# A change to a kernel

A Trainium2 kernel in raw Bass. Each change is traced through the code before it is run; then its result is given, and at the end why.

## The inputs

From the reference program:

~~~python
D_MODEL = 1024
BATCH = 1
SEQ = 512
DEPTH = 2
N_MIXERS = 2
N_NSA_LAYERS = (DEPTH + N_MIXERS - 1) // N_MIXERS
N_DIFF_LAYERS = DEPTH // N_MIXERS
REL_BUCKETS = 32
REL_MAX_DIST = 128
N_BIAS_MAPS = 16
NSA_HEADS = 16
NSA_GROUPS = 4
NSA_HPG = NSA_HEADS // NSA_GROUPS
NSA_HEAD_DIM = D_MODEL // NSA_HEADS
NSA_WIDTH = NSA_HEADS * NSA_HEAD_DIM
NSA_KV = NSA_GROUPS * NSA_HEAD_DIM
CMP_BLOCK = 32
CMP_STRIDE = 16
CMP_HIDDEN = 2 * NSA_HEAD_DIM
SEL_BLOCK = 64
SEL_TOPK = 8
WINDOW = 512
NSA_QBLOCK = 64
NSA_SPLIT_SIZES = [NSA_WIDTH] + [NSA_KV] * 6 + [3 * NSA_HEADS, NSA_WIDTH]
NSA_IN = sum(NSA_SPLIT_SIZES)
DIFF_HEADS = 8
DIFF_HALF = D_MODEL // (2 * DIFF_HEADS)
DIFF_VDIM = 2 * DIFF_HALF
DIFF_WIDTH = DIFF_HEADS * DIFF_VDIM
DIFF_IN = 4 * DIFF_WIDTH
DIFF_QBLOCK = 128
NEG = -1e30
BIG = 1e9
EPS = 1e-6
GRID_W = 64
NA_WIN_ROWS = 8
NA_WIN_COLS = 16
NA_HEADS = 16
NA_HEAD_DIM = D_MODEL // NA_HEADS
MLA_HEADS = 16
MLA_Q_RANK = 384
MLA_KV_RANK = 256
MLA_NOPE = 64
def setup_inputs(seed=0):
    out = dict(first_inputs(seed))
    for name, value in second_inputs(seed + 1).items():
        if name != "x":
            out[name + "_2"] = value
    return out
def setup_inputs(seed=0):
    import zlib
    import numpy as np
    out = dict(_drawn_inputs(seed))
    spreads = {}
    factors = {'diff_lambda_k1': 3.055,
     'diff_lambda_k2': 2.743,
     'norm_g_2': 6.584,
     'na_rpb_2': 8.0,
     'mla_q_norm_2': 8.0,
     'mla_kv_norm_2': 8.0,
     'ple_norm_2': 115.894}
    for name, (base, spread) in spreads.items():
        noise = np.random.default_rng([zlib.crc32(name.encode()), seed]).standard_normal(out[name].shape)
        drawn = base * np.exp(spread * noise) if base else spread * noise
        out[name] = __import__('jax').numpy.asarray(drawn.astype(out[name].dtype))
    for name, factor in factors.items():
        out[name] = (out[name] * factor).astype(out[name].dtype)
    return out
~~~

## The kernel

This version passes the check below. Parts that the changes do not touch are left out, as marked.

~~~python
from contextlib import ExitStack
import numpy as np
import concourse.bass as bass
from concourse import mybir
F32 = mybir.dt.float32
F32R = mybir.dt.float32r
ALU = mybir.AluOpType
ACT = mybir.ActivationFunctionType
AX = mybir.AxisListType.X
P = 128
D = 1024
T = 512
NT = T // P
KC = D // P
# ... lines 15 to 17 left out
MASKED = -1e30
BUCKETS = 32
HEADS = 16
DIFF_HEADS = 8
LAMBDA_INIT = 0.8 - 0.6 * float(np.exp(-0.3))
SPAN = 1024
STRIP = 896
CMP = 31
GRID_W = 64
RPB_ROW = 31
Q_RANK, KV_RANK = 384, 256
ROPE = 32
PLE = 256
GATES = 3 * HEADS
RUNS = {}
N_UNITS = 0
N_BLOCKS = 0
def _run(name, blocks, nks, width, mode, k0=0, parts=None):
    global N_UNITS, N_BLOCKS
    taker = "act" if name.endswith(("_z", "gate", "cmp0", "cmp1", "proj")) else "dve"
    parts = parts or blocks
    RUNS[name] = dict(name=name, blocks=blocks, nks=nks, width=width, mode=mode, k0=k0, parts=parts,
                      unit=N_UNITS, block=N_BLOCKS, taker=taker,
                      taken=sum(4 * r["parts"] for r in RUNS.values() if r["taker"] == taker),
                      others=sum(4 * r["parts"] for r in RUNS.values() if r["taker"] != taker))
    N_UNITS += blocks * len(nks)
    N_BLOCKS += parts
# ... lines 45 to 60 left out
_run("na_q", 2, (4, 4), 512, "features")
_run("na_k", 2, (4, 4), 512, "features")
_run("na_out", 2, (4, 4), 512, "tokens")
# ... lines 64 to 75 stand in the diff
GAINS = ["pre0", "post0", "pre1", "post1", "na", "ple0", "mla", "latent", "ple1", "final"]
def _program(nc, A, out):
    with ExitStack() as ctx:
        def sb(name, cols, dt=F32):
            return ctx.enter_context(nc.sbuf_tensor(name, [P, cols], dt))
        def sem(name):
            return ctx.enter_context(nc.semaphore(name))
        x = sb("x", NT * D)
        U_AT = (nc.sbuf_base + 31) // 32 * 32
# ... lines 85 to 91 stand in the diff
        half_exp = sb("half_exp", 1)
        neg_max = sb("neg_max", 4 * NT)
        row_sum = sb("row_sum", 4 * NT)
        inv = sb("inv", 4 * NT)
        zero = sb("zero", 1)
        neg_lam = sb("neg_lam", 4)
        gate = sb("gate", NT * 48)
# ... lines 99 to 105 stand in the diff
            NTH.append(NTH[BEFORE[n]] + 1)
        RING_AT = (nc.sbuf_base + 31) // 32 * 32
        sb("ring_place", SLOTS * 2 * UNIT)
        def ring(name, slot, part, cols, dt):
            return nc.alloc_sbuf_tensor_at(f"{name}{slot}", [P, cols], dt, offset=RING_AT + 4 * (2 * slot + part) * UNIT)
# ... lines 111 to 122 left out
        split = nc.alloc_sbuf_tensor_at("split", [P, 6 * KC * T], F32R, offset=ARENA_AT)
        x_scratch = nc.dram_tensor("x_scratch", (T, D), F32, kind="Internal").ap()
        psum = ctx.enter_context(nc.psum_tensor("psum", [P, 8, 512], F32))
        def bank(n, width=512):
            return psum[:, n, 0:width]
        def at(off, width=512, lo=0, hi=P):
            return arena[lo:hi, bass.ds(off, width)] if not isinstance(off, int) else arena[lo:hi, off:off + width]
        QT, KT, V, Z = 0, 4096, 8192, 12288
        TAIL = 16384
        w_loaded = [sem(f"w_loaded{b}") for b in range(SLOTS)]
        w_high, w_ready = sem("w_high"), sem("w_ready")
        w_used = sem("w_used")
        bank_done = sem("bank_done")
        bank_free = {"act": sem("bank_free_act"), "dve": sem("bank_free_dve")}
        x_in, const_in = [sem(f"x_in{t}") for t in range(NT)], sem("const_in")
        gain_in = [sem("gain_in0"), sem("gain_in1")]
        out_written = sem("out_written")
        dve_step, act_step, pool_step, pe_step = sem("dve_step"), sem("act_step"), sem("pool_step"), sem("pe_step")
        own = {"dve": [dve_step, 0], "act": [act_step, 0], "pool": [pool_step, 0], "pe": [pe_step, 0]}
        def done(who, ins):
            own[who][1] += 1
            ins.then_inc(own[who][0], 1)
        def settle(who, eng):
            eng.wait_ge(own[who][0], own[who][1])
        split_hi = sem("split_hi")
# ... lines 148 to 153 stand in the diff
                self.name, self.list, self.steps, self.branches = name, steps, len(steps), branches
                self.groups, self.last, self.shift = self.steps // (2 * branches), last, shift
                self.low_out, self.out_sum = sem(f"{name}_low_out"), sem(f"{name}_out_sum")
                self.gate_step, self.gated = sem(f"{name}_gate_step"), sem(f"{name}_gated")
                self.scored, self.taken, self.exp = sem(f"{name}_scored"), sem(f"{name}_taken"), sem(f"{name}_exp")
                self.inv, self.p = sem(f"{name}_inv"), sem(f"{name}_p")
                self.turned, self.high, self.low = sem(f"{name}_turned"), sem(f"{name}_high"), sem(f"{name}_low")
                self.pv, self.out = sem(f"{name}_pv"), sem(f"{name}_out")
                self.strip = [sem(f"{name}_strip0"), sem(f"{name}_strip1")]
            def group(self, g):
                return self.list[2 * self.branches * g][:2]
            def groups_until(self, u):
                return 1 + max(g for g in range(self.groups) if self.group(g)[0] <= u)
        def causal_steps(pairs):
            return [(u, h, 2 * h + r, tuple(range(2 * h + r + 1))) for u in range(pairs) for h in range(2) for r in range(2)]
        def full_steps(pairs):
            return [(2 * v + w, h, 2 * h + r, tuple(range(NT))) for v in range(pairs // 2) for h in range(2)
                    for w in range(2) for r in range(2)]
# ... lines 172 to 176 left out
        diff_scaled = sem("diff_scaled")
        head_sum = sem("head_sum")
        head_square, head_mean, head_root = sem("head_square"), sem("head_mean"), sem("head_root")
        head_scaled, head_turned, head_out = sem("head_scaled"), sem("head_turned"), sem("head_out")
# ... lines 181 to 187 stand in the diff
            s = i % 4
            home = w_free[SLOT[RUNS[f.name + "_out"]["unit"] + 2]]
            if f is na_flow:
                return home[:, s * T + m * 2 * P:s * T + m * 2 * P + n]
            return home[:, s * 2 * T + m * T:s * 2 * T + m * T + n]
# ... lines 193 to 198 stand in the diff
        def pt_pair(buf, d, m, first, second):
            c = (d % 2) * 4 * T + m * T
            if first is None:
                return buf[:, c + 2 * T + second * P:c + 2 * T + (second + 1) * P]
            if second is None:
                return buf[:, c + first * P:c + (first + 1) * P]
            c += first * P
            return bass.AP(buf[:].tensor, buf[:, c:c + 1].offset, [buf[:].ap[0], [2 * T + (second - first) * P, 2], [1, P]])
# ... lines 207 to 257 left out
        def split_high(act, n, part=0, parts=1):
            b = SLOT[n]
            act.wait_ge(w_loaded[b], 16 * (NTH[n] + 1))
            c = piece(part, parts)
            high = nc.scalar.activation(w_hi[b][:, c], w_raw[b][:, c], ACT.Copy)
            if part + 1 == parts:
                high.then_inc(w_high, 1)
        def split_low(pool, n, part=None, parts=4):
            b = SLOT[n]
            pool.wait_ge(w_high, n + 1)
            c = slice(0, UNIT) if part is None else piece(part, parts)
            low = nc.gpsimd.tensor_tensor(w_lo[b][:, c], w_raw[b][:, c], w_hi[b][:, c].bitcast(F32), ALU.subtract)
            if part in (None, parts - 1):
                low.then_inc(w_ready, 1)
# ... lines 272 to 278 left out
        LATENT_HI, LATENT_LO, LXN, CQ = 0, 4096, 8192, 20992
        WIDE_FROM = {"ple0_proj": (PHI, PLO), "ple1_proj": (PHI, PLO), "mla_k": (LATENT_HI, LATENT_LO), "mla_v": (LATENT_HI, LATENT_LO)}
        def products(pe, run, i, a, j, banks=4, gated_by=None, between=None, base=0, chunks=None):
# ... lines 282 to 285 left out
            for k in chunks or range(nk):
# ... lines 287 to 290 left out
                for wl, ul in ((0, 1), (1, 0), (0, 0)):
# ... lines 292 to 303 left out
                    else:
                        lhs, rhs = uu[:, at_u + j * P:at_u + (j + 1) * P], ww[:, c:c + min(w, 512)]
                        dst = bank(j, min(w, 512))
                    mm = nc.tensor.matmul(dst, lhs, rhs, start=(a == 0 and k == 0 and (wl, ul) == (0, 1)),
                                          stop=(a + 1 == u and k + 1 == nk and (wl, ul) == (0, 0)))
            return mm
        def project_tensor(pe, name, banks=4, gated_by=None, only=None, between=None, begun=False, base=0):
            run = RUNS[name]
            u = len(run["nks"])
            for i in only or range(run["parts"]):
                for a in range(1 if begun else 0, u):
                    pe.wait_ge(w_ready, run["unit"] + (0 if run["parts"] > run["blocks"] else u * i) + a + 1)
                    for j in range(banks):
                        if a == 0:
                            wait_bank(pe, run, i, j)
                        mm = products(pe, run, i, a, j, banks, gated_by,
                                      between.get((i, a, j)) if between else None, base=base)
                        if a + 1 == u:
                            mm.then_inc(bank_done, 4 // banks)
                    if a + 1 < u:
                        mm.then_inc(w_used, 1)
        def gated_half(pe, f):
            run = RUNS[f.name + "_out"]
            pe.wait_ge(w_ready, run["unit"] + 2)
            for j, chunks, last in ((0, (0, 1, 2), False), (1, (0, 1, 2), False), (0, (3,), True), (1, (3,), True),
                                    (2, None, True), (3, None, True)):
                mm = products(pe, run, 0, 1, j, gated_by=f, chunks=chunks)
                if last:
                    mm.then_inc(bank_done, 1)
        def begin_last(pe, f):
            run = RUNS[f.last]
            pe.wait_ge(w_ready, run["unit"] + 3)
            for j in range(NT):
                mm = products(pe, run, 1, 0, j, base=4)
# ... lines 338 to 355 stand in the diff
            for i in range(run["blocks"]):
                for a in range(len(run["nks"])):
                    if not (ends and i == run["blocks"] - 1 and a == len(run["nks"]) - 1):
                        split_low(pool, next_unit(run, i, a))
        def project_scalar(act, name, take=None, banks=4, halves=False, only=None, split_at=None):
            run = RUNS[name]
            wide = run["parts"] > run["blocks"]
            for i in only or range(run["parts"]):
                for a in range(len(run["nks"])):
                    if a + 1 == len(run["nks"]) and take:
                        for j in range(banks):
                            act.wait_ge(bank_done, 4 * (run["block"] + i) + (j + 1 if banks == 4 else 4))
                            if halves:
                                take(i, j).then_inc(split_hi, 1)
# ... lines 370 to 384 left out
        def project_vector(dve, name, take, banks=4, halves=False, only=None):
            run = RUNS[name]
            for i in only or range(run["parts"]):
                for j in range(banks):
                    dve.wait_ge(bank_done, 4 * (run["block"] + i) + (j + 1 if banks == 4 else 4))
                    take(i, j).then_inc(bank_free["dve"], 4 // banks if banks != 2 else 1 + 2 * j)
        def to_features(place, scale=1.0):
# ... lines 392 to 394 left out
        def to_tokens(place, row, width=512):
            def take(i, j):
                return nc.vector.tensor_scalar(at(place + j * row + i * 512, width), bank(j, width), 1.0, None, ALU.mult)
            return take
        def split_features_act(high, scale=1.0):
# ... lines 400 to 403 left out
        def split_features_dve(name, nth, high, low, scale=1.0):
# ... lines 405 to 540 left out
        def split_next(act, name, i, a):
            split_high(act, next_unit(RUNS[name], i, a))
        def split_next_low(pool, name, i, a):
            split_low(pool, next_unit(RUNS[name], i, a))
# ... lines 545 to 771 left out
            def low(i):
                n = keys(f, i)
                dve.wait_ge(f.high, i + 1)
                if i >= 4:
                    dve.wait_ge(f.pv, i // 2 - 1)
                c = pt_cols(i, 0, n)
                nc.vector.tensor_tensor(u_lo[:, c], bank(4 + i % 2, n), u_hi[:, c].bitcast(F32), ALU.subtract).then_inc(f.low, 1)
# ... lines 779 to 805 left out
            def high(i):
                n = keys(f, i)
                act.wait_ge(f.turned, i + 1)
                if i >= 4:
                    act.wait_ge(f.pv, i // 2 - 1)
                nc.scalar.activation(u_hi[:, pt_cols(i, 0, n)], bank(4 + i % 2, n), ACT.Copy).then_inc(f.high, 1)
# ... lines 812 to 872 left out
        QP_SLOT = SLOT[RUNS["mla_out"]["unit"] + 1]
        q_rope, k_rope = (w_hi[QP_SLOT], w_lo[QP_SLOT]), (spare_r[:, 0:T], spare_r[:, T:2 * T])
        N_PCT, N_VZ, N_CK, N_PC, N_REP, N_OUT = 16384, 18432, 20480, 20608, 20608, 22656
# ... lines 876 to 879 left out
        def sum_place(f, g, rows=slice(0, P)):
# ... lines 881 to 905 left out
        def value_place(f, d, m, kt):
            u = f.list[2 * d][0]
            if f is nsa_flow:
                v = 3 * KC * T + (kt * 8 + 4 * (1 - f.list[2 * d][4]) + 2 * (u // 4) + m) * P
            else:
                v = VH + (kt * HEADS + 2 * u + m) * P
            return split[:, v:v + P]
# ... lines 913 to 930 left out
        def pair_tensor(pe, f):
# ... lines 932 to 944 left out
            def rotary_scores(steps):
# ... lines 946 to 948 left out
                products = [(i, m, rotary_products(f, i, m)) for i in steps for m in range(2)]
                for nth in range(3):
                    for i, m, pairs in products:
                        mm = nc.tensor.matmul(score_place(f, i, m), *pairs[nth], start=False, stop=(nth == 2))
                        if nth == 2:
                            mm.then_inc(f.scored, 1)
            def turn(i):
# ... lines 956 to 958 left out
                for m in range(2):
# ... lines 960 to 964 left out
                    for kt in range(n // P):
                        tr = nc.tensor.transpose(psum[:, 4 + m, kt * P:(kt + 1) * P], p_map(f, i, m, n)[:, kt * P:(kt + 1) * P], ident[:])
                    tr.then_inc(f.turned, 1)
            def values(d, m):
                g, br = d // B, d % B
                u, h = f.list[2 * d][0], f.list[2 * d][1]
                pe.wait_ge(f.low, 4 * d + m + 3)
                if m == 0 and br == 0 and g >= 2:
                    pe.wait_ge(f.out_sum, 2 * g - 2)
                if f.last and m == 0 and g < 2:
                    pe.wait_ge(bank_free["dve"], last_taken(f, 2 + g))
                o = psum[:, 6 + g % 2, m * 2 * P:(m + 1) * 2 * P]
                few, more = (f.list[2 * d + r][3] for r in range(2))
                shared = [kt for kt in more if kt in few]
                order = shared + [kt for kt in few + more if kt not in shared]
                for kt in order:
# ... lines 981 to 987 stand in the diff
                if f is nsa_flow and br == 0:
                    j, kv = u % 4, 2 * (u // 4) + m
                    for place in (N_PC, N_PCT):
                        c = place + kv * T + 2 * h * P
                        mm = nc.tensor.matmul(o, split[:, N_VZ + (kv * 4 + j) * P:N_VZ + (kv * 4 + j + 1) * P],
                                              split[:, c:c + 2 * P], start=False, stop=False, skip_group_check=True)
                mm.then_inc(f.pv, 1)
# ... lines 995 to 1020 left out
        def pair_vector(dve, f):
            B = f.branches
            def score(i):
# ... lines 1024 to 1028 left out
                for m in range(2):
                    dve.wait_ge(f.scored, 2 * i + m + 1)
                    nc.vector.tensor_tensor_reduce(
                        out=p_map(f, i, m, n), in0=score_bank(i, m, n), in1=bias_of(f, i, m), scale=-1.0,
                        scalar=BIG, op0=ALU.add, op1=ALU.min, accum_out=stat_of(neg_max, i, m)).then_inc(f.taken, 1)
            def inverse(i):
                dve.wait_ge(f.exp, 2 * i + 2)
                nc.vector.reciprocal(stat_of(inv, i, 0, 2), stat_of(row_sum, i, 0, 2)).then_inc(f.inv, 1)
            def low(i):
# ... lines 1038 to 1044 stand in the diff
                if g >= 2:
                    dve.wait_ge(f.gated, g - 1)
                for m in range(2):
                    nc.vector.tensor_tensor(sum_place(f, g, slice(64 * m, 64 * m + 64)),
                                            psum[0:64, 6 + g % 2, m * 2 * P:(m + 1) * 2 * P],
# ... lines 1050 to 1060 stand in the diff
                if j >= 0 and j % (2 * B) == 0:
                    add_out(j // (2 * B))
                if 0 <= i - 2 < f.steps and not (f.last and i in (LAG + 1, LAG + 2)):
# ... lines 1064 to 1071 stand in the diff
                n = keys(f, i)
                for m in range(2):
# ... lines 1074 to 1082 stand in the diff
            if f is na_flow:
                used, count = consumed(BEFORE[RUNS["na_out"]["unit"] + 2])
                act.wait_ge(used, count)
                load_strips(act, f, 1)
            for i in range(f.steps + LAG + 4):
                if 0 <= i - 1 < f.steps:
# ... lines 1089 to 1094 stand in the diff
                    last_keys_high(act, f, 2)
                    high(0)
                    last_keys_high(act, f, 3)
# ... lines 1098 to 1108 left out
        def in_columns(part, u, h, n):
            o = split[:, part + u * T:part + (u + 1) * T]
            edge, _ = rotated(o)
# ... lines 1112 to 1117 left out
        def pair_pool(pool, f):
# ... lines 1119 to 1125 left out
            def gate_out(g):
# ... lines 1127 to 1129 left out
                nc.gpsimd.tensor_tensor(o, o, x[:, c:c + 2 * P], ALU.mult).then_inc(f.gate_step, 1)
# ... lines 1131 to 1138 left out
                for o_, hi_, lo_ in places:
                    ins = nc.gpsimd.tensor_tensor(lo_, o_, hi_.bitcast(F32), ALU.subtract)
                ins.then_inc(f.gated, 1)
            for i in range(2, f.steps + LAG + 5):
                if i - 2 < f.steps - (1 if f is na_flow else 0):
# ... lines 1144 to 1149 stand in the diff
                if j >= 0 and j % (2 * B) == 0:
                    gate_out(j // (2 * B))
# ... lines 1152 to 1154 left out
        N_KC, N_X, N_CONST, N_CB, N_HID, N_MX = 16384, 18432, 22400, 22656, 24704, 24704 + 248
# ... lines 1156 to 1158 left out
        lam_sum, lam_exp = sem("lam_sum"), sem("lam_exp")
        def setup_scalar(act):
            act.dma_start(ident[:], A["ident"]).then_inc(const_in, 16)
            load_gain(act, 0)
            act.dma_start(subln[:], A["subln"]).then_inc(const_in, 16)
            act.dma_start(at(LAMBDAS, 256), bass.AP(A["lambdas"].tensor, 0, [[0, P], [1, 256]])).then_inc(const_in, 16)
# ... lines 1165 to 1264 left out
        def compress_hidden_vector(dve):
# ... lines 1266 to 1273 left out
            for side in range(2):
                ins = nc.vector.tensor_tensor(hidden_of(side), bank(4 + side, PART), hidden_of(side), ALU.add)
# ... lines 1276 to 1519 left out
        def gate_vector(dve, c, nth):
            run = RUNS[f"ple{nth}_gate"]
            def take(i, j):
# ... lines 1523 to 1525 left out
                dst = x[:, j * D + i * 512:j * D + i * 512 + 512]
# ... lines 1527 to 1539 left out
        def gate_pool(pool, c, nth):
# ... lines 1541 to 1555 left out
            root_x(pool, c, 2)
            root_x(pool, c, 3)
# ... lines 1558 to 1569 stand in the diff
        lat_turned, lat_high, lat_low = (sem(f"lat_{n}") for n in ("turned", "high", "low"))
        def latent_squares(act):
            run = RUNS["mla_ckv"]
# ... lines 1573 to 1579 stand in the diff
            for s, (lo, n) in enumerate(LATENT):
                c = slice(L_MEAN + 4 * s, L_MEAN + 4 * s + 4)
# ... lines 1582 to 1586 left out
        def latent_scale(dve):
            wait_gain(dve, 7)
            dve.wait_ge(lat_rstd, 1)
# ... lines 1590 to 1600 stand in the diff
                for k in range(n // P):
                    tr = nc.tensor.transpose(psum[:, turn_bank(t, s), k * P:(k + 1) * P], at(LXN + t * 640 + lo + k * P, P), ident[:])
                tr.then_inc(lat_turned, 1)
# ... lines 1604 to 1611 left out
        def latent_high(act, t):
            for s in range(2):
                act.wait_ge(lat_turned, 2 * t + s + 1)
                nc.scalar.activation(latent_place(t, s, False), latent_bank(t, s), ACT.Copy).then_inc(lat_high, 1)
        def latent_low(dve, t):
            for s in range(2):
# ... lines 1618 to 1676 stand in the diff
            turn_tile(pe, first_chain, 0)
            turn_tile(pe, first_chain, 1)
# ... lines 1679 to 1699 left out
            project_by_tile(pe, "diff_out", diff_flow, {(0, 2): lambda: turn_tile(pe, na_chain, 0), (0, 3): lambda: turn_tile(pe, na_chain, 1)})
# ... lines 1701 to 1708 left out
            project_tensor(pe, "na_out", gated_by=na_flow, only=(0,), begun=True)
            project_tensor(pe, "na_out", gated_by=na_flow, only=(1,))
            ple_tensor(pe, ple_chains[0], 0)
# ... lines 1712 to 1723 stand in the diff
            project_tensor(pe, "mla_out", gated_by=mla_flow, only=(1,))
            ple_tensor(pe, ple_chains[1], 1)
            gate_tensor(pe, ple_chains[1], "ple1_gate", None)
        @block.scalar
        def _(act):
# ... lines 1729 to 1736 left out
            project_scalar(act, "nsa_k", lambda i, j: nc.scalar.activation(split[:, KH + j * T:KH + (j + 1) * T], bank(j), ACT.Copy),
                           halves=True, only=(1,), split_at=0)
# ... lines 1739 to 1796 left out
            act.wait_ge(na_flow.taken, 2 * na_flow.steps)
# ... lines 1798 to 1800 left out
            act.wait_ge(na_flow.gated, 2 * KC)
# ... lines 1802 to 1806 left out
            for t in range(NT):
                act.dma_start(x_scratch[t * P:(t + 1) * P], x[:, t * D:(t + 1) * D]).then_inc(x_spilled, 16)
            load_rope(act)
# ... lines 1810 to 1816 stand in the diff
            for j in range(NT):
                latent_high(act, j)
                act.wait_ge(bank_done, 4 * (RUNS["mla_z"]["block"] + 1) + j + 1)
                silu_x(1, j).then_inc(bank_free["act"], 1)
# ... lines 1821 to 1827 left out
            act.wait_ge(mla_flow.gated, 2 * KC)
# ... lines 1829 to 1834 left out
        def _(pool):
# ... lines 1836 to 1849 left out
            residual_pool(pool, ple_chains[0], 0)
            gate_pool(pool, mla_chain, 0)
# ... lines 1852 to 1860 stand in the diff
        @block.vector
        def _(dve):
# ... lines 1863 to 1869 left out
            def low_keys(i, j):
                dve.wait_ge(split_hi, 4 + j + 1)
# ... lines 1872 to 1888 left out
            project_vector(dve, "na_q", near_query_dve(12), halves=True)
            project_vector(dve, "na_k", split_features_dve("k", 14, KH, KL), halves=True, only=(0,))
# ... lines 1891 to 1900 stand in the diff
            project_vector(dve, "mla_v", split_heads_dve(18, by_head), halves=True)
            mla_q_vector(dve)
# ... lines 1903 to 1907 left out
def _constants():
    inv = (1.0 / (np.float32(10000.0) ** (np.arange(0, ROPE, 2, dtype=np.float32) / np.float32(ROPE)))).astype(np.float32)
# ... lines 1910 to 1916 stand in the diff
    nf = np.maximum(dist, 1).astype(np.float32)
    large = exact + (np.log(nf / np.float32(exact)) / np.float32(np.log(128 / exact))
                     * np.float32(BUCKETS - exact)).astype(np.int32)
    bucket = np.where(dist < exact, dist, np.minimum(large, BUCKETS - 1))
    rows = np.full((HEADS, SPAN), MASKED, np.float32)
# ... lines 1922 to 1952 left out
def _layout(inputs):
# ... lines 1954 to 1958 left out
    mats = {"nsa_q0": w[:, :D][:, cols[:512]], "nsa_q1": w[:, :D][:, cols[512:]], "nsa_k": np.concatenate([m[:, 64 * g:64 * g + 64] for g in range(4) for m in kv[:2]] + [kv[2], kv[4]], 1),
            "nsa_v": np.concatenate([kv[3], kv[5]], 1), "nsa_gate": w[:, 2560:2608], "nsa_z": w[:, 2608:][:, cols],
            "nsa_out": f["nsa_w_out"][0][cols]}
    for n, name in enumerate(("q", "k", "v", "z")):
        mats[f"diff_{name}"] = f["diff_w_in"][0][:, n * D:(n + 1) * D]
# ... lines 1964 to 1979 stand in the diff
        mats[f"ple{i}_gate"], mats[f"ple{i}_proj"] = f["ple_w_gate_2"][i], f["ple_w_proj_2"][i]
    units = []
    for name, run in RUNS.items():
# ... lines 1983 to 2013 left out
~~~

## The check

Each version is built for the chip and then run in the instruction-level simulator with its race detector on. The run must end, and the outputs must be finite and agree with the reference within bounds. A version can fail by a data race, a semaphore race, a deadlock, NaN or inf, wrong values, a read of memory that it has not written, or a refusal by the build. The simulator fills memory that was never written with NaN and refuses most reads of bytes that still belong to an earlier tile. The race detector takes semaphore waits and drains, with what follows from them, as order. Queue order serves between TensorE's matmuls and transposes, except in the row-tile case below; on another engine it does not order a compute instruction's write after an earlier compute instruction's read, whatever the distance. It also counts as data races, when nothing orders them, two engines on one PSUM bank and 32-partition quadrant, reads included; two matmuls from different row tiles of one tiling mode into one bank and quadrant; and two Pool instructions in which different Q7 cores both read or both write the same 16 partitions, the cores being counted from each operand's start partition. A wait on an engine's compute instruction covers its earlier compute instructions. Most reads of SBUF or PSUM bytes last written under another tensor's name are refused, padding included.

## Change 1, to the kernel above

~~~diff
--- before.py
+++ after.py
@@ -64,12 +64,11 @@
 _run("ple0_proj", 1, (2,), 1024, "tokens", parts=2)
 _run("ple0_gate", 2, (4, 4), 512, "tokens")
 _run("mla_cq", 1, (4, 4), 384, "tokens")
-_run("mla_ckv", 1, (4, 4), 256, "tokens")
-_run("mla_rope", 1, (8,), 256, "features")
+_run("mla_ckv", 1, (4, 4), 288, "tokens")
 _run("mla_z", 2, (4, 4), 512, "features")
 _run("mla_k", 1, (2,), 1024, "features", parts=2)
 _run("mla_v", 1, (2,), 1024, "tokens", parts=2)
-_run("mla_q", 4, (3,), 512, "features")
+_run("mla_q", 3, (3,), 512, "features")
 _run("mla_out", 2, (4, 4), 512, "tokens")
 _run("ple1_proj", 1, (2,), 1024, "tokens", parts=2)
 _run("ple1_gate", 2, (4, 4), 512, "tokens")
@@ -85,7 +84,10 @@
         sb("u_place", KC * T)
         u_hi = nc.alloc_sbuf_tensor_at("u_hi", [P, KC * T], F32R, offset=U_AT)
         u_free = nc.alloc_sbuf_tensor_at("u_free", [P, KC * T], F32, offset=U_AT)
-        u_lo = sb("u_lo", KC * T, F32R)
+        U_LO_AT = (nc.sbuf_base + 31) // 32 * 32
+        sb("u_low_place", KC * T)
+        u_lo = nc.alloc_sbuf_tensor_at("u_lo", [P, KC * T], F32R, offset=U_LO_AT)
+        u_low_free = nc.alloc_sbuf_tensor_at("u_low_free", [P, KC * T], F32, offset=U_LO_AT)
         gain = [sb(f"gain{b}", D) for b in range(2)]
         ident = sb("ident", P)
         stat = sb("stat", 48)
@@ -99,7 +101,7 @@
         subln = sb("subln", DIFF_HEADS)
         SLOTS = 3
         SLOT, BEFORE, NTH = list(range(SLOTS)), [None] * SLOTS, [0] * SLOTS
-        swapped = [RUNS[name]["unit"] + 1 for name in ("diff_out", "na_out")]
+        swapped = [RUNS["diff_out"]["unit"] + 1, RUNS["na_out"]["unit"] + 1, RUNS["mla_out"]["unit"]]
         for n in range(SLOTS, N_UNITS):
             BEFORE.append(n - 2 if n in swapped else n - 4 if n - 1 in swapped else n - SLOTS)
             SLOT.append(SLOT[BEFORE[n]])
@@ -148,6 +150,7 @@
         x_spilled, x_back = sem("x_spilled"), sem("x_back")
         block = ctx.enter_context(nc.Block())
         LAG = 3
+        MLA_SCALE = (64 + ROPE) ** -0.5
         QH, QL, KH, KL, VH, VL = (n * KC * T for n in range(6))
         class Flow:
             def __init__(self, name, steps, branches, last=None, shift=1):
@@ -181,7 +184,7 @@
         near_tiles = ((0, 3), (0, 1), (1, 2), (2, 3))
         na_flow = Flow("na", [(u, h, 2 * h + r, near_tiles[2 * h + r]) for u in range(HEADS // 2)
                               for h in range(2) for r in range(2)], 1, "na_k")
-        mla_flow = Flow("mla", full_steps(HEADS // 2), 1)
+        mla_flow = Flow("mla", full_steps(HEADS // 2), 1, "mla_q")
         def keys(f, i):
             return P * len(f.list[i][3])
         def p_map(f, i, m, n):
@@ -193,6 +196,8 @@
         def stat_of(buf, i, m, count=1):
             c = (i % 4) * 2 + m
             return buf[:, c:c + count]
+        def pt_step(f, i):
+            return i + 2 if f is mla_flow else i
         def pt_cols(i, m, n):
             c = (i // 2 % 2) * 4 * T + (i % 2) * 2 * T + m * T
             return slice(c, c + n)
@@ -338,18 +343,23 @@
             mm.then_inc(w_used, 1)
         def last_keys(pe, f, j):
             run = RUNS[f.last]
-            pe.wait_ge(w_ready, run["unit"] + 4)
-            products(pe, run, 1, 1, j, base=4).then_inc(bank_done, 1)
+            pe.wait_ge(w_ready, run["unit"] + run["blocks"] * len(run["nks"]))
+            products(pe, run, run["blocks"] - 1, len(run["nks"]) - 1, j, base=4).then_inc(bank_done, 1)
         def last_taken(f, j):
-            return 4 + RUNS[f.last]["taken"] + 4 + j + 1
+            return 4 + RUNS[f.last]["taken"] + 4 * (RUNS[f.last]["blocks"] - 1) + j + 1
+        def last_place(f):
+            return (QH, QL, MLA_SCALE) if f is mla_flow else (KH, KL, 1.0)
         def last_keys_high(act, f, j):
-            act.wait_ge(bank_done, 4 * (RUNS[f.last]["block"] + 1) + j + 1)
-            at_ = KH + (4 + j) * T
-            nc.scalar.activation(split[:, at_:at_ + T], bank(4 + j), ACT.Copy).then_inc(split_hi, 1)
+            high, _, scale = last_place(f)
+            act.wait_ge(bank_done, 4 * (RUNS[f.last]["block"] + RUNS[f.last]["blocks"] - 1) + j + 1)
+            at_ = high + (4 + j) * T
+            nc.scalar.activation(split[:, at_:at_ + T], bank(4 + j), ACT.Copy, scale=scale).then_inc(split_hi, 1)
         def last_keys_low(dve, f, nth, j):
+            high, low, scale = last_place(f)
             dve.wait_ge(split_hi, 4 * (nth + 1) + j + 1)
-            hi_, lo_ = KH + (4 + j) * T, KL + (4 + j) * T
-            nc.vector.tensor_tensor(split[:, lo_:lo_ + T], bank(4 + j), split[:, hi_:hi_ + T].bitcast(F32), ALU.subtract)\
+            hi_, lo_ = high + (4 + j) * T, low + (4 + j) * T
+            nc.vector.scalar_tensor_tensor(out=split[:, lo_:lo_ + T], in0=bank(4 + j), scalar=scale,
+                                           in1=split[:, hi_:hi_ + T].bitcast(F32), op0=ALU.mult, op1=ALU.subtract)\
                 .then_inc(bank_free["dve"], 1)
         def project_pool(pool, name, ends=False):
             run = RUNS[name]
@@ -981,7 +991,7 @@
                     a, b = (tiles.index(kt) if kt in tiles else None for tiles in (few, more))
                     dst = o.rearrange("p (r c) -> p r c", r=2) if kt in shared else o[:, P:2 * P] if a is None else o[:, 0:P]
                     for nth, buf in enumerate((u_lo, u_hi)):
-                        mm = nc.tensor.matmul(dst, value_place(f, d, m, kt), pt_pair(buf, d, m, a, b),
+                        mm = nc.tensor.matmul(dst, value_place(f, d, m, kt), pt_pair(buf, pt_step(f, 2 * d) // 2, m, a, b),
                                               start=(br == 0 and m == 0 and kt == order[0] and nth == 0),
                                               stop=(br == B - 1 and m == 1 and kt == order[-1] and nth == 1),
                                               skip_group_check=True)
@@ -1038,7 +1048,7 @@
                 n = keys(f, i)
                 for m in range(2):
                     dve.wait_ge(f.high, 2 * i + m + 1)
-                    c = pt_cols(i, m, n)
+                    c = pt_cols(pt_step(f, i), m, n)
                     nc.vector.tensor_tensor(u_lo[:, c], bank(4 + m, n), u_hi[:, c].bitcast(F32), ALU.subtract).then_inc(f.low, 1)
             def add_out(g):
                 dve.wait_ge(f.low_out, g + 1)
@@ -1050,11 +1060,11 @@
                                             out_place(f)[64:P, m * 2 * P:(m + 1) * 2 * P], ALU.add).then_inc(f.out_sum, 1)
             for i in range(f.steps + LAG + 5):
                 if f.last and i in (1, LAG):
-                    last_keys_low(dve, f, 14, i // 2)
+                    last_keys_low(dve, f, 20 if f is mla_flow else 14, i // 2)
                 if f.last and i == LAG + 1:
                     inverse(LAG - 1)
                     inverse(LAG)
-                    last_keys_low(dve, f, 14, 2)
+                    last_keys_low(dve, f, 20 if f is mla_flow else 14, 2)
                 if 0 <= i - LAG - 1 < f.steps:
                     low(i - LAG - 1)
                 j = i - LAG - 5 - 2 * (B - 1)
@@ -1064,8 +1074,16 @@
                     inverse(i - 2)
                 if i < f.steps:
                     score(i)
+                if f is mla_flow and i == 1:
+                    rope_sin_part(dve, 2)
+                    rope_sin_part(dve, 3)
+                if f is mla_flow and i == 2:
+                    rope_add(dve, 2)
+                    rope_add(dve, 3)
+                if f is mla_flow and i in (5, 6):
+                    rope_low_part(dve, i - 3)
                 if f.last and i == LAG + 1:
-                    last_keys_low(dve, f, 14, 3)
+                    last_keys_low(dve, f, 20 if f is mla_flow else 14, 3)
         def pair_scalar(act, f):
             B = f.branches
             def high(i):
@@ -1074,9 +1092,11 @@
                     act.wait_ge(f.turned, 2 * i + m + 1)
                     if i >= 4 and m == 0:
                         act.wait_ge(f.pv, 2 * (i // 2 - 1))
-                    nc.scalar.activation(u_hi[:, pt_cols(i, m, n)], bank(4 + m, n), ACT.Copy).then_inc(f.high, 1)
+                    nc.scalar.activation(u_hi[:, pt_cols(pt_step(f, i), m, n)], bank(4 + m, n), ACT.Copy).then_inc(f.high, 1)
             def low_out(g):
                 act.wait_ge(f.pv, 2 * B * (g + 1))
+                if f is mla_flow and g == 0:
+                    act.wait_ge(rope_q_lo, 4)
                 if g >= 1:
                     act.wait_ge(f.out_sum, 2 * g)
                 nc.scalar.activation(out_place(f)[64:P, 0:T], psum[64:P, 6 + g % 2, :], ACT.Copy).then_inc(f.low_out, 1)
@@ -1089,6 +1109,11 @@
                     exps(act, f, i - 1)
                     if f is not mla_flow and i % (4 * B) == 0 and i // (4 * B) + 1 < HEADS // 2:
                         load_strips(act, f, i // (4 * B) + 1)
+                if f is mla_flow and i == 4:
+                    rope_high_part(act, 2)
+                    rope_high_part(act, 3)
+                if f is mla_flow and 10 <= i < 14:
+                    split_high(act, RUNS["mla_out"]["unit"], i - 10, 4)
                 if f.last and i in (1, LAG):
                     last_keys_high(act, f, i // 2)
                 if f.last and i == LAG + 1:
@@ -1144,6 +1169,8 @@
                     normalise(i - 2)
                 if f is na_flow and i == f.steps:
                     normalise(f.steps - 1)
+                if f is mla_flow and 16 <= i < 24:
+                    split_low(pool, RUNS["mla_out"]["unit"], i - 16, 8)
                 if f is mla_flow and i == f.steps + LAG + 2:
                     split_low(pool, RUNS["mla_out"]["unit"] + 1)
                 j = i - LAG - 5 - 2 * (B - 1)
@@ -1558,12 +1585,15 @@
             split_low(pool, n + 3)
         COS, SIN = gain[0][:, 0:T], gain[0][:, T:2 * T]
         ROPE_TMP = 6 * KC * T
+        ROPE_ROWS, ROPE_COS, ROPE_SIN = 23808, 24064, 24192
         assert ROPE_TMP + T <= ARENA
+        rope_keys, rope_turned = sem("rope_keys"), sem("rope_turned")
         rope_in, rope_high = sem("rope_in"), sem("rope_high")
-        MLA_SCALE = (64 + ROPE) ** -0.5
         def load_rope(act):
             act.wait_ge(chain_normed, mla_chain.n + NT)
             act.dma_start(gain[0][:], A["rope"]).then_inc(rope_in, 16)
+            act.dma_start(at(ROPE_ROWS, 2 * P), A["rope_rows"]).then_inc(rope_in, 16)
+        CROW = Q_RANK + KV_RANK + ROPE
         LATENT = ((0, Q_RANK), (Q_RANK, KV_RANK))
         L_SQUARE, L_MEAN, L_RSTD = 24, 32, 40
         lat_square, lat_mean, lat_rstd, lat_normed = (sem(f"lat_{n}") for n in ("square", "mean", "rstd", "normed"))
@@ -1573,7 +1603,7 @@
             for t in range(NT):
                 act.wait_ge(bank_free["dve"], 4 + run["taken"] + t + 1)
                 for s, (lo, n) in enumerate(LATENT):
-                    nc.scalar.activation(at(LXN + t * 640 + lo, n), at(CQ + t * 640 + lo, n), ACT.Square,
+                    nc.scalar.activation(at(LXN + t * 640 + lo, n), at(CQ + t * CROW + lo, n), ACT.Square,
                                          accum_out=stat[:, L_SQUARE + 4 * s + t:L_SQUARE + 4 * s + t + 1]).then_inc(lat_square, 1)
         def latent_roots(pool):
             pool.wait_ge(lat_square, 2 * NT)
@@ -1590,11 +1620,13 @@
             for t in range(NT):
                 for s, (lo, n) in enumerate(LATENT):
                     nc.vector.scalar_tensor_tensor(
-                        out=at(LXN + t * 640 + lo, n), in0=at(CQ + t * 640 + lo, n),
+                        out=at(LXN + t * 640 + lo, n), in0=at(CQ + t * CROW + lo, n),
                         scalar=stat[:, L_RSTD + 4 * s + t:L_RSTD + 4 * s + t + 1], in1=gain[1][:, lo:lo + n],
                         op0=ALU.mult, op1=ALU.mult).then_inc(lat_normed, 1)
         def latent_turn(pe, t):
             pe.wait_ge(lat_normed, 2 * t + 2)
+            if t == 1:
+                pe.wait_ge(rope_high, 2)
             if t >= 2:
                 pe.wait_ge(lat_low, 2 * t - 2)
             for s, (lo, n) in enumerate(LATENT):
@@ -1618,59 +1650,100 @@
                 dve.wait_ge(lat_high, 2 * t + s + 1)
                 nc.vector.tensor_tensor(latent_place(t, s, True), latent_bank(t, s), latent_place(t, s, False).bitcast(F32), ALU.subtract)\
                     .then_inc(lat_low, 1)
-        def mla_rope_vector(dve):
-            dve.wait_ge(bank_free["dve"], 4 + RUNS["mla_rope"]["taken"])
-            dve.sem_inc(bank_free["dve"], 4)
-            dve.wait_ge(rope_in, 16)
-            dve.wait_ge(bank_done, 4 * RUNS["mla_rope"]["block"] + 4)
-            done("dve", nc.vector.tensor_tensor(at(ROPE_TMP), bank(4), COS, ALU.mult))
-            done("dve", nc.vector.tensor_tensor(at(QT), bank(5), SIN, ALU.mult))
+        def by_tile(off):
+            return at(off, P).rearrange("p (t c) -> p t c", t=NT)
+        def rope_keys_vector(dve):
+            dve.wait_ge(rope_in, 32)
+            dve.wait_ge(bank_free["dve"], 4 + RUNS["mla_ckv"]["taken"] + 4)
+            k = at(CQ, NT * CROW).rearrange("p (t c) -> p t c", t=NT)[:, :, Q_RANK + KV_RANK:CROW]
+            cos, sin, half = by_tile(ROPE_ROWS), by_tile(ROPE_ROWS + P), ROPE // 2
+            done("dve", nc.vector.tensor_tensor(by_tile(ROPE_COS), k, cos, ALU.mult))
+            done("dve", nc.vector.tensor_tensor(by_tile(ROPE_SIN)[:, :, 0:half], k[:, :, half:ROPE], sin[:, :, 0:half], ALU.mult))
+            done("dve", nc.vector.tensor_tensor(by_tile(ROPE_SIN)[:, :, half:ROPE], k[:, :, 0:half], sin[:, :, half:ROPE], ALU.mult))
             settle("dve", dve)
-            done("dve", nc.vector.tensor_tensor(at(QT), at(QT), at(ROPE_TMP), ALU.add))
-            settle("dve", dve)
-            nc.vector.tensor_scalar(k_rope[0], at(QT), 1.0, None, ALU.mult).then_inc(rope_high, 1)
+            four = [P, NT, 4, ROPE]
+            nc.vector.tensor_tensor(at(ROPE_TMP).rearrange("p (t r c) -> p t r c", t=NT, r=4),
+                                    by_tile(ROPE_COS).unsqueeze(2).to_broadcast(four),
+                                    by_tile(ROPE_SIN).unsqueeze(2).to_broadcast(four), ALU.add).then_inc(rope_keys, 1)
+        def rope_keys_tensor(pe):
+            pe.wait_ge(rope_keys, 1)
+            for t in range(NT):
+                tr = nc.tensor.transpose(psum[:, 7, t * P:(t + 1) * P], at(ROPE_TMP + t * P, P), ident[:])
+            tr.then_inc(rope_turned, 1)
+        def rope_keys_split(dve):
+            dve.wait_ge(rope_turned, 1)
+            nc.vector.tensor_scalar(k_rope[0], bank(7), 1.0, None, ALU.mult).then_inc(rope_high, 1)
             dve.wait_ge(rope_high, 1)
-            nc.vector.tensor_tensor(k_rope[1], at(QT), k_rope[0].bitcast(F32), ALU.subtract).then_inc(rope_high, 1)
+            nc.vector.tensor_tensor(k_rope[1], bank(7), k_rope[0].bitcast(F32), ALU.subtract).then_inc(rope_high, 1)
+        rope_raw, rope_swapped, rope_sin = sem("rope_raw"), sem("rope_swapped"), sem("rope_sin")
+        rope_cos, rope_sum = sem("rope_cos"), sem("rope_sum")
         rope_q_hi, rope_q_lo = sem("rope_q_hi"), sem("rope_q_lo")
-        def rope_sum(j):
-            return u_free[:, (3 + j) * T:(4 + j) * T]
+        def raw_place(j, n=1):
+            return u_low_free[:, (4 + j) * T:(4 + j + n) * T]
+        def swapped_place(j):
+            return gain[1][:, j % 2 * T:(j % 2 + 1) * T]
+        def cos_place(j):
+            return u_low_free[:, 3 * T:4 * T] if j == 3 else u_free[:, 3 * T:4 * T] if j == 2 else u_free[:, (4 + j) * T:(5 + j) * T]
+        def swap_halves(act, pair):
+            act.wait_ge(rope_raw, 2 * pair + 2)
+            for g in range(4):
+                for s in range(2):
+                    to, of = 32 * g + 16 * s, 32 * g + 16 * (1 - s)
+                    act.dma_start(gain[1][to:to + 16, :], raw_place(2 * pair, 2)[of:of + 16, :]).then_inc(rope_swapped, 16)
+        def rope_high_part(act, j):
+            act.wait_ge(rope_sum, j + 1)
+            nc.scalar.activation(q_rope[0][:, j * T:(j + 1) * T], swapped_place(j), ACT.Copy).then_inc(rope_q_hi, 1)
+        def rope_low_part(dve, j):
+            dve.wait_ge(rope_q_hi, j + 1)
+            nc.vector.tensor_tensor(q_rope[1][:, j * T:(j + 1) * T], swapped_place(j), q_rope[0][:, j * T:(j + 1) * T].bitcast(F32),
+                                    ALU.subtract).then_inc(rope_q_lo, 1)
+        def rope_sin_part(dve, j):
+            dve.wait_ge(rope_swapped, 16 * 8 * (j // 2 + 1))
+            nc.vector.tensor_tensor(swapped_place(j), swapped_place(j), SIN, ALU.mult).then_inc(rope_sin, 1)
+        def rope_add(dve, j):
+            dve.wait_ge(rope_cos, j + 1)
+            dve.wait_ge(rope_sin, j + 1)
+            nc.vector.tensor_tensor(swapped_place(j), swapped_place(j), cos_place(j), ALU.add).then_inc(rope_sum, 1)
         def mla_q_scalar(act):
             run = RUNS["mla_q"]
-            for i in range(2):
-                for j in range(NT):
-                    act.wait_ge(bank_done, 4 * (run["block"] + i) + j + 1)
-                    at_ = QH + j * T + i * 4 * T
-                    nc.scalar.activation(split[:, at_:at_ + T], bank(j), ACT.Copy, scale=MLA_SCALE).then_inc(split_hi, 1)
-                split_next(act, "mla_q", i, 0)
-            split_next(act, "mla_q", 2, 0)
             for j in range(NT):
-                act.wait_ge(rope_high, 3 + j)
-                nc.scalar.activation(q_rope[0][:, j * T:(j + 1) * T], rope_sum(j), ACT.Copy).then_inc(rope_q_hi, 1)
+                act.wait_ge(bank_done, 4 * run["block"] + j + 1)
+                nc.scalar.activation(raw_place(j), bank(j), ACT.Copy, scale=MLA_SCALE).then_inc(rope_raw, 1)
+                if j == 1:
+                    swap_halves(act, 0)
+            split_next(act, "mla_q", 0, 0)
+            def high(j):
+                act.wait_ge(bank_done, 4 * (run["block"] + 1) + j + 1)
+                nc.scalar.activation(split[:, QH + j * T:QH + (j + 1) * T], bank(j), ACT.Copy, scale=MLA_SCALE).then_inc(split_hi, 1)
+            high(0)
+            rope_high_part(act, 0)
+            rope_high_part(act, 1)
+            high(1)
+            act.wait_ge(rope_q_lo, 2)
+            swap_halves(act, 1)
+            high(2)
+            high(3)
         def mla_q_vector(dve):
+            run = RUNS["mla_q"]
             halves = split_features_dve("mla_q", 20, QH, QL, MLA_SCALE)
-            run = RUNS["mla_q"]
-            def low_rope(j):
-                dve.wait_ge(rope_q_hi, j + 1)
-                nc.vector.tensor_tensor(q_rope[1][:, j * T:(j + 1) * T], rope_sum(j), q_rope[0][:, j * T:(j + 1) * T].bitcast(F32),
-                                        ALU.subtract).then_inc(rope_q_lo, 1)
-            for i in range(4):
-                for j in range(NT):
-                    dve.wait_ge(bank_done, 4 * (run["block"] + i) + j + 1)
-                    if i < 2:
-                        halves(i, j).then_inc(bank_free["dve"], 1)
-                    elif i == 2:
-                        nc.vector.scalar_tensor_tensor(out=rope_sum(j), in0=bank(j), scalar=MLA_SCALE, in1=COS,
-                                                       op0=ALU.mult, op1=ALU.mult).then_inc(bank_free["dve"], 1)
-                    else:
-                        if j:
-                            dve.wait_ge(rope_high, 2 + j)
-                        nc.vector.scalar_tensor_tensor(out=at(ROPE_TMP), in0=bank(j), scalar=MLA_SCALE, in1=SIN,
-                                                       op0=ALU.mult, op1=ALU.mult).then_inc(bank_free["dve"], 1)
-                        dve.wait_ge(bank_free["dve"], 4 + run["taken"] + 4 * i + j + 1)
-                        nc.vector.tensor_tensor(rope_sum(j), rope_sum(j), at(ROPE_TMP), ALU.add).then_inc(rope_high, 1)
-                        if j:
-                            low_rope(j - 1)
-            low_rope(3)
+            def low(j):
+                dve.wait_ge(bank_done, 4 * (run["block"] + 1) + j + 1)
+                halves(0, j).then_inc(bank_free["dve"], 1)
+            for j in range(NT):
+                dve.wait_ge(rope_raw, j + 1)
+                nc.vector.scalar_tensor_tensor(out=cos_place(j), in0=bank(j), scalar=MLA_SCALE, in1=COS,
+                                               op0=ALU.mult, op1=ALU.mult).then_inc(rope_cos, 1)
+                dve.wait_ge(rope_cos, j + 1)
+                dve.sem_inc(bank_free["dve"], 1)
+            for j in range(2):
+                rope_sin_part(dve, j)
+            for j in range(2):
+                rope_add(dve, j)
+            low(0)
+            for j in range(2):
+                rope_low_part(dve, j)
+            for j in range(1, NT):
+                low(j)
         @block.tensor
         def _(pe):
             setup_tensor(pe)
@@ -1712,12 +1785,12 @@
             gate_tensor(pe, ple_chains[0], "ple0_gate", mla_chain)
             project_turning(pe, mla_chain, "mla_cq", TWO_TO_TURN)
             project_tensor(pe, "mla_ckv")
-            project_tensor(pe, "mla_rope", banks=2, base=4)
-            project_tensor(pe, "mla_z", only=(0,))
+            project_tensor(pe, "mla_z", only=(0,), between={(0, 0, 2): lambda: rope_keys_tensor(pe)})
             project_tensor(pe, "mla_z", only=(1,), between={(1, 1, j): (lambda j: lambda: latent_turn(pe, j))(j) for j in range(NT)})
             pe.wait_ge(lat_low, 2 * NT)
-            for name in ("mla_k", "mla_v", "mla_q"):
+            for name in ("mla_k", "mla_v"):
                 project_tensor(pe, name)
+            project_tensor(pe, "mla_q", only=(0, 1))
             begin(pe, mla_flow)
             pair_tensor(pe, mla_flow)
             project_tensor(pe, "mla_out", gated_by=mla_flow, only=(0,), begun=True)
@@ -1810,7 +1883,6 @@
             project_scalar(act, "mla_cq")
             project_scalar(act, "mla_ckv")
             latent_squares(act)
-            project_scalar(act, "mla_rope")
             act.wait_ge(x_spilled, 16 * 8 + 2 * 16 * NT)
             project_scalar(act, "mla_z", silu_x, only=(0,))
             split_next(act, "mla_z", 1, 0)
@@ -1852,9 +1924,9 @@
             project_pool(pool, "mla_cq")
             project_pool(pool, "mla_ckv")
             latent_roots(pool)
-            for name in ("mla_rope", "mla_z", "mla_k", "mla_v"):
+            for name in ("mla_z", "mla_k", "mla_v"):
                 project_pool(pool, name)
-            project_pool(pool, "mla_q", ends=True)
+            split_next_low(pool, "mla_q", 0, 0)
             pair_pool(pool, mla_flow)
             residual_pool(pool, ple_chains[1], 1)
             gate_pool(pool, final_chain, 1)
@@ -1891,10 +1963,11 @@
             pair_vector(dve, na_flow)
             residual_vector(dve, ple_chains[0], 0)
             gate_vector(dve, mla_chain, 0)
-            project_vector(dve, "mla_cq", to_tokens(CQ, 640, Q_RANK))
-            project_vector(dve, "mla_ckv", to_tokens(CQ + Q_RANK, 640, KV_RANK))
-            mla_rope_vector(dve)
+            project_vector(dve, "mla_cq", to_tokens(CQ, CROW, Q_RANK))
+            project_vector(dve, "mla_ckv", to_tokens(CQ + Q_RANK, CROW, KV_RANK + ROPE))
+            rope_keys_vector(dve)
             latent_scale(dve)
+            rope_keys_split(dve)
             for t in range(NT):
                 latent_low(dve, t)
             project_vector(dve, "mla_k", split_features_dve("k", 16, KH, KL), halves=True)
@@ -1910,7 +1983,9 @@
     ang = _column_order().astype(np.float32)[None, :] * inv[:, None]
     cos, sin = np.cos(ang), np.sin(ang)
     rope = np.concatenate([np.tile(np.concatenate([cos, cos]), (4, 1)), np.tile(np.concatenate([-sin, sin]), (4, 1))], axis=1)
-    return dict(rope=rope, ident=np.eye(P, dtype=np.float32))
+    rows = np.stack([np.concatenate([cos, cos]), np.concatenate([-sin, sin])])
+    rows = rows.reshape(2, ROPE, NT, P).transpose(3, 0, 2, 1).reshape(P, 2 * NT * ROPE)
+    return dict(rope=rope, rope_rows=rows, ident=np.eye(P, dtype=np.float32))
 def _bias_rows(table):
     dist = np.arange(512)
     exact = BUCKETS // 2
@@ -1964,16 +2039,11 @@
         mats[f"na_{name}"] = f["na_w_in_2"][0][:, n * D:(n + 1) * D]
     mats["diff_out"], mats["na_out"], mats["mla_out"] = f["diff_w_out"][0], f["na_w_out_2"][0], f["mla_w_out_2"][0]
     w = f["mla_w_in_2"][0]
-    mats["mla_cq"], mats["mla_ckv"] = w[:, :Q_RANK], w[:, Q_RANK:Q_RANK + KV_RANK]
-    r = w[:, Q_RANK + KV_RANK:Q_RANK + KV_RANK + ROPE]
-    swapped = np.concatenate([r[:, 16:], r[:, :16]], 1)
-    mats["mla_rope"] = np.concatenate([r] * 4 + [swapped] * 4, 1)
+    mats["mla_cq"], mats["mla_ckv"] = w[:, :Q_RANK], w[:, Q_RANK:Q_RANK + KV_RANK + ROPE]
     mats["mla_z"] = w[:, Q_RANK + KV_RANK + ROPE:]
     q = f["mla_w_qb_2"][0].reshape(Q_RANK, HEADS, 96)
     stacked = np.array([4 * r + o for r in range(4) for o in (0, 2, 1, 3)])
-    mats["mla_q"] = np.concatenate([
-        q[:, :, :64].reshape(Q_RANK, D), q[:, stacked, 64:96].reshape(Q_RANK, 512),
-        np.concatenate([q[:, stacked, 80:96], q[:, stacked, 64:80]], 2).reshape(Q_RANK, 512)], 1)
+    mats["mla_q"] = np.concatenate([q[:, stacked, 64:96].reshape(Q_RANK, 512), q[:, :, :64].reshape(Q_RANK, D)], 1)
     k = f["mla_w_kvb_2"][0].reshape(KV_RANK, HEADS, P)
     mats["mla_k"], mats["mla_v"] = k[:, :, :64].reshape(KV_RANK, D), k[:, :, 64:].reshape(KV_RANK, D)
     for i in range(2):
~~~

### Trace

1. The diff, hunk by hunk.
- Runs: `mla_ckv` width becomes 288, `mla_rope` goes, `mla_q` has 3 blocks of one unit.
- `u_low_free` is an F32 alias of `u_lo`. `swapped` gains `mla_out` unit 0. `MLA_SCALE` moves up. `mla_flow.last` becomes "mla_q".
- `pt_step` shifts the turned-probability columns of mla by two steps (u_hi, u_lo).
- `last_keys*`, `last_taken` and `last_place` are generalised (banks 4 to 7, `split_hi`, `bank_free["dve"]`).
- The pair loops of DVE, ACT and Pool gain rope parts 2 and 3 and the splits of `mla_out` unit 0.
- Key rope: `rope_rows` DMA, `CROW` = 672, products in token rows, transposes into bank 7.
- Query rope: block 0 raw to `u_low_free`, halves swapped by DMA into `gain[1]`.
- Host: `rope_rows`, the order of `mla_q` columns, no swapped copies.

2. Slots. Let n be the first `mla_out` unit; q0, q1, q2 are n-3, n-2, n-1. `BEFORE[n]` = n-2 (q1) and `BEFORE[n+1]` = n-3 (q0), while n+2 follows q2. So `QP_SLOT` is q0's slot. Do `q_rope` writes overrun PE's reads of q0? ACT passes `bank_done` for j=0..3 of block 0 before `rope_high_part(act, 0)`, so all four q0 products are complete. DVE's write to `w_lo` follows `rope_q_hi`. Three distinct slots; no overlap.

3. Counts on `bank_free["dve"]` for mla_q. Block 0 gives four `sem_inc`, block 1 four from `halves`, block 2 four from `last_keys_low`. `last_taken(f, j)` = 4 + taken + 8 + j + 1, which agrees. Each `sem_inc` runs on the sequencer, which alone would not mean completion, but `dve.wait_ge(rope_cos, j + 1)` stands before it, and `rope_raw` shows that ACT's read of that bank ended too.

4. `split_hi` numbers. K takes 16 and 17, V 18 and 19, and `halves(0, j)` takes nth 20. `last_keys_low(dve, f, 20, j)` waits for 4*21 + j + 1, the next four. ACT increments in `high(0..3)`, then in `last_keys_high`. The numbers agree.

5. Key rope memory. CQ rows cover 20992 to 23680. The tables are 23808 to 24064, COS 24064 to 24192, SIN 24192 to 24320, TMP 24576 to 25088. No two overlap. `k` is [P,4,32] at offset 640 of each row, written by the `mla_ckv` evacuation of width 288, with `bank_free` waited to 4 + taken + 4. Three products settle before the broadcast add. Its inputs have three free dims (t, r, c), the 3-D form that the Trainium skill, in its page on DVE scalar operands, gives for tensor_tensor. `rope_rows` after transpose is (128, 2, 4, 32): cos in the first 128 columns, then sin. Row p of tile t carries angle t*128+p, matching the columns that the transposes produce.

6. Bank 7. PE waits `rope_keys` at (0,0,2) of mla_z; DVE supplies it after the ckv evacuation, with no wait on mla_z. DVE reads bank 7 in `rope_keys_split`, after `latent_scale`, which needs only Pool's roots and the latent gain. `latent_turn` with t=1 waits `rope_high` 2. `turn_bank` is left out; if t=0 used bank 7 this guard would be too late, which the printed lines do not show.

7. Query rope, first pair. ACT writes raw 0 and 1, waits `rope_raw` 2 and issues 8 DMAs; `rope_swapped` reaches 128. DVE multiplies by SIN, adds cos, waits through `rope_sin` and `rope_cos`. ACT `high(0)`, then `rope_high_part` 0 and 1. DVE `low(0)`, then both low parts. ACT waits `rope_q_lo` 2 before pair 1. Do DMAs overwrite `gain[1]` too soon? DVE's low parts waited `rope_q_hi`, so both engines' reads are over. Pair 1 brings the count to 256, and its batch follows the wait for 128, so increments of two batches cannot mix. A cycle? PE's block 1 needs the `sem_inc` calls, which precede every swap wait in DVE's order. None.

8. Second pair inside the flow. DVE i=1: sin parts 2 and 3 (256 from DMAs issued before the flow). DVE i=2: adds. ACT i=4: high parts, `rope_sum` 3 and 4 already on their way. DVE i=5, 6: low parts. `low_out(0)` waits `rope_q_lo` 4, which closes the reuse if `out_place` lies in `gain[1]`. DVE first needs `low_out` at i=8, after the low parts; no cycle.

9. u columns. `raw_place` uses u_low 4T to 8T; cos uses u 4T, 5T, 3T and u_low 3T. With the shift, steps 0 and 1 write 4T to 8T; steps 2 and 3 write 0 to 4T. u_lo step 1 is written at DVE i=5, after the swap wait at i=1. u_hi 4T is written after `rope_sum` 2 was seen by ACT. u_hi 3T (step 3, m=1) comes after ACT waited `rope_sum` 4 at i=4, and u_lo 3T later still. `pt_pair` reads with buffer d+1, the same parity as the writes, and the `pv` guards keep their two-buffer distance. Bytes are rewritten as u_hi or u_lo before PE reads them.

10. Last block. `last_keys` multiplies block 2, unit 0, into bank 4+j, with start at k=0. Its query features 4 to 7 serve u ≥ 4, first met at step 16; DVE finishes j=3 at i=4. `scalar_tensor_tensor` has one PSUM tensor input, which is legal, and for na the scale of 1.0 changes nothing.

11. Splits. ACT prints q2's split (`split_next(act, "mla_q", 0, 0)`), and Pool likewise. `last_keys` awaits it at unit + 3. `mla_out` unit 0 was formerly split by the removed `split_next(act, "mla_q", 2, 0)` and `project_pool(pool, "mla_q", ends=True)`, and is now split at i=10..13 and 16..23. ACT part 3 and Pool part 7 carry the single increments.

12. Other unseen lines: `rotary_scores`' wait on `rope_q_lo` must be below 3 at step 0, `begin` must not call `begin_last` for mla, and the load of gain 8 must follow the SIN reads at i=1. None of these is printed, so none is a finding.

13. Weighing. No printed line yields a fault. The riskiest new access is pair 1's swap into `gain[1]`, closed by `act.wait_ge(rope_q_lo, 2)`. The remaining danger is a deadlock through a rotary wait in omitted lines. The forecast is a pass.

Verdict before the run: it passes the check (chance of passing: 68 in 100).

### Result

The version failed with a data race.

~~~text
RaceCondition: Single-core race (core 0)
READ(w_hi2_55) without proper synchronization with prior op WRITE(w_free2_64) which is Activation instruction #1033, but this READ is only synchronized with Activation instructions through #1032.
Prior Instruction I-11745 : ACT Activation wait:S[mla_taken]>=1 out=[dt.float32@w_free2_64_set:[[4096, 128], [1, 512]], dt.float32@row_sum_set:[[16, 128], [1, 1]]] in=[dt.float32@w_free2_64_set:[[4096, 128], [1, 512]], dt.float32@neg_max_set:[[16, 128], [1, 1]], -1, 0] func=ActivationFunctionType.Exp  update:S[mla_exp]++1
Current Instruction I-7964 :  PE Matmult wait:S[w_ready]>=79 out=[dt.float32@psum_set+2560:[[4096, 128], [1, 512]]] in=[dt.float32r@u_lo_51_set:[[4096, 128], [1, 512]], dt.float32r@w_hi2_55_set+128:[[2048, 128], [1, 128]]] start_tensor_calc=True stop_tensor_calc=False tile_size=(128, 128) tile_position=(0, 0) 
~~~

## Trying a fix

The current instruction is PE's `last_keys` for j=1: start set, PSUM offset 2560 (bank 5), `w_ready` at 79, weights from `w_hi2`, column 128. The prior one is ACT's first Exp (#1033), which writes `w_free2` columns 0 to 511 over those weights; PE is ordered only through #1032. `p_map` takes its home from `SLOT` of `mla_out` unit 2. With n the first `mla_out` unit, the change's `swapped` entry leaves `BEFORE[n+2]` = n-1, the q2 that it now keeps for the flow. DVE's scores land there too. Waiting would give wrong weights or stall the flow, so the home needs a slot already consumed. q0's holds `q_rope`; q1's is free if n follows q2 instead. A repair sets predecessors n-1, n-3, n-2. For na, unit 2 follows the unit that `begin_last` consumed.

~~~diff
--- before.py
+++ after.py
@@ -104,5 +104,6 @@
         swapped = [RUNS["diff_out"]["unit"] + 1, RUNS["na_out"]["unit"] + 1, RUNS["mla_out"]["unit"]]
         for n in range(SLOTS, N_UNITS):
-            BEFORE.append(n - 2 if n in swapped else n - 4 if n - 1 in swapped else n - SLOTS)
+            BEFORE.append(n - 1 if n == swapped[2] else n - 2 if n in swapped else
+                          n - 4 if n - 1 in swapped or n - 2 == swapped[2] else n - SLOTS)
             SLOT.append(SLOT[BEFORE[n]])
             NTH.append(NTH[BEFORE[n]] + 1)
~~~

DVE passes the last `bank_done` of block 1 before its first score, so q1's slot is free for the maps. q2 stays whole until `last_keys`; `mla_out` unit 0 then loads there, before ACT's splits at i=10 to 13. `q_rope` keeps q0's slot, and n+3 still follows n. The left-out loader likely waits on `consumed(BEFORE[n])` and guards the home by unit number. If not, or if the first fault hid a gain or rotary race, it fails. Chance of passing: 68 in 100.

The patched version passed the check.

The pass confirms that the slot order was the fault; no chip ran the patched version. It cures it: the maps and the kept weights no longer share bytes, and no wait was added. The patch gives up an early refill: `mla_out` unit 0 now follows the last `mla_q` unit instead of the one before it. That the left-out loader waits by `consumed(BEFORE[n])` and guards the home by unit number was a guess, marked likely; those lines are not printed. The "first Exp" is the first of the mla flow. No other printed place needs mending.

## Why change 1 failed

The deciding rule comes from the check: an access on one engine and a write of the same bytes on another need a semaphore wait, or what follows from one, between them. The Trainium skill's architecture overview calls such unsynchronised access a real hazard. Before the change `mla_flow` had no `last`, and `project_tensor` used up all of `mla_q` before the flow, so the home could lie in the last unit's slot. A chip could multiply by probabilities instead of weights (not run).

The trace in hindsight. Step 2 worked out the mapping correctly ("n+2 follows q2"), then closed with "Three distinct slots; no overlap". It tested only `QP_SLOT` against q0 and never looked up the other user of the ring, the `home` line with its `+ 2`.

Step 10 placed block 2's products in the flow without asking what shares their weights' bytes. `score(0)` and `exps(act, f, 0)` write `home` at the start of the flow, while ACT takes the results of `last_keys` for j = 2 and 3 only at i = `LAG` + 1. No printed wait puts those reads before the writes.

`na_flow` showed the safe pattern: its home is not in the slot of the last `na_k` unit.

Step 13 is false in saying that no printed line yields a fault. Its riskiest access, the swap into `gain[1]`, was not what failed, and the patched version passed with it unchanged.

To carry over. When a change defers a weight unit's products into a later phase or reorders the slot ring, recompute the slot of every buffer that borrows ring space in that phase. If one borrows the deferred unit's slot, its first write must be ordered after the last read of that unit; otherwise give it another slot.
